# A change to a kernel

A Trainium2 kernel in Tile. Each change is traced through the code before it is run; then its result is given, and at the end why.

## The inputs

From the reference program:

~~~python
D_MODEL = 1024
BATCH = 1
SEQ = 256
DEPTH = 2
MLA_HEADS = 8
MLA_NOPE_DIM = 64
MLA_ROPE_DIM = 32
MLA_V_DIM = 64
MLA_Q_LORA = 256
MLA_KV_LORA = 128
ROPE_THETA = 10000.0
FOX_HEADS = 8
FOX_HEAD_DIM = 64
Q_BLOCK = 128
D_FF = 3584
N_EXPERTS = 8
TOP_K = 2
RMS_EPS = 1e-6
MLA_WIDTH = MLA_HEADS * MLA_V_DIM
FOX_WIDTH = FOX_HEADS * FOX_HEAD_DIM
MLA_QK_DIM = MLA_NOPE_DIM + MLA_ROPE_DIM
IN_WIDTHS = (MLA_Q_LORA, MLA_KV_LORA, MLA_ROPE_DIM, FOX_WIDTH, FOX_WIDTH, FOX_WIDTH, FOX_HEADS, D_MODEL, D_MODEL)
IN_COLS = sum(IN_WIDTHS)
N_DENSE = (DEPTH + 1) // 2
N_MOE = DEPTH // 2
kernel_name = "hybrid_mla_fox_gated_moe_adaln"
_drawn_inputs = setup_inputs
def setup_inputs(seed: int = 0) -> dict:
    key = jax.random.key(seed)
    ks = iter(jax.random.split(key, 40))
    def nrm(shape, scale):
        return jax.random.normal(next(ks), shape, jnp.float32) * scale
    def gain(shape):
        return 1.0 + nrm(shape, 0.02)
    x = nrm((BATCH, SEQ, D_MODEL), 1.0)
    c = nrm((BATCH, D_MODEL), 1.0)
    offsets = jax.random.randint(next(ks), (BATCH, 1), 0, 2048, dtype=jnp.int32)
    positions = offsets + jnp.arange(SEQ, dtype=jnp.int32)[None, :]
    return {
        "x": x,
        "c": c,
        "positions": positions,
        "ada_w": nrm((DEPTH, 2, D_MODEL, 3 * D_MODEL), 0.5 * D_MODEL ** -0.5),
        "ada_b": nrm((DEPTH, 2, 3 * D_MODEL), 0.02),
        "norm_mix_g": gain((DEPTH, D_MODEL)),
        "norm_ffn_g": gain((DEPTH, D_MODEL)),
        "w_in": nrm((DEPTH, D_MODEL, IN_COLS), D_MODEL ** -0.5),
        "b_forget": jax.random.uniform(next(ks), (DEPTH, FOX_HEADS), jnp.float32, 1.0, 4.0),
        "q_norm_g": gain((DEPTH, MLA_Q_LORA)),
        "w_uq": nrm((DEPTH, MLA_Q_LORA, MLA_HEADS * MLA_QK_DIM), MLA_Q_LORA ** -0.5),
        "kv_norm_g": gain((DEPTH, MLA_KV_LORA)),
        "w_ukv": nrm((DEPTH, MLA_KV_LORA, MLA_HEADS * (MLA_NOPE_DIM + MLA_V_DIM)), MLA_KV_LORA ** -0.5),
        "w_branch_mla": nrm((DEPTH, MLA_WIDTH, D_MODEL), MLA_WIDTH ** -0.5),
        "w_branch_fox": nrm((DEPTH, FOX_WIDTH, D_MODEL), FOX_WIDTH ** -0.5),
        "w_out": nrm((DEPTH, D_MODEL, D_MODEL), D_MODEL ** -0.5),
        "dense_w_gate": nrm((N_DENSE, D_MODEL, D_FF), D_MODEL ** -0.5),
        "dense_w_up": nrm((N_DENSE, D_MODEL, D_FF), D_MODEL ** -0.5),
        "dense_w_down": nrm((N_DENSE, D_FF, D_MODEL), D_FF ** -0.5),
        "moe_w_router": nrm((N_MOE, D_MODEL, N_EXPERTS), D_MODEL ** -0.5),
        "moe_w_gate": nrm((N_MOE, N_EXPERTS, D_MODEL, D_FF), D_MODEL ** -0.5),
        "moe_w_up": nrm((N_MOE, N_EXPERTS, D_MODEL, D_FF), D_MODEL ** -0.5),
        "moe_w_down": nrm((N_MOE, N_EXPERTS, D_FF, D_MODEL), D_FF ** -0.5),
        "final_norm_g": gain((D_MODEL,)),
    }
def setup_inputs(seed=0):
    import zlib
    import numpy as np
    out = dict(_drawn_inputs(seed))
    spreads = {}
    factors = {'norm_mix_g': 8.0,
     'norm_ffn_g': 3.563,
     'q_norm_g': 8.0,
     'kv_norm_g': 8.0,
     'final_norm_g': 2.908}
    for name, (base, spread) in spreads.items():
        noise = np.random.default_rng([zlib.crc32(name.encode()), seed]).standard_normal(out[name].shape)
        drawn = base * np.exp(spread * noise) if base else spread * noise
        out[name] = __import__('jax').numpy.asarray(drawn.astype(out[name].dtype))
    for name, factor in factors.items():
        out[name] = (out[name] * factor).astype(out[name].dtype)
    return out
~~~

## The kernel

This version passes the check below. Parts that the changes do not touch are left out, as marked.

~~~python
from contextlib import ExitStack
import concourse.bass as bass
import concourse.tile as tile
from concourse import mybir
from concourse._compat import with_exitstack
F32 = mybir.dt.float32
F32R = mybir.dt.float32r
BF16 = mybir.dt.bfloat16
I32 = mybir.dt.int32
AF = mybir.ActivationFunctionType
OP = mybir.AluOpType
AX = mybir.AxisListType
P = 128
D = 1024
KT = D // P
S = 256
NT = S // P
DEPTH = 2
H = 8
HD = 64
FF = 3584
NE = 8
EPS = 1e-6
NEG = -1e30
TWO_PI = 6.283185307179586
INV_FREQ = [1.0, 0.5623413324356079, 0.3162277638912201, 0.17782793939113617,
# ... lines 27 to 32 left out
MAGIC = 12582912.0
RAW_BUFS = 4
RAWX_BUFS = 3
HL_BUFS = 3
class Unit:
    def __init__(self, parts, zero=None):
        self.parts = parts
        self.zero = zero
class Work:
    def __init__(self, fn):
        self.fn = fn
@with_exitstack
def trunk(
    ctx: ExitStack,
    tc: tile.TileContext,
    x, c, positions, ada_w, ada_b, norm_mix_g, norm_ffn_g, w_in, b_forget,
# ... lines 49 to 52 left out
):
    nc = tc.nc
    PSUM = bass.MemoryType.PSUM
    cst = ctx.enter_context(tc.tile_pool(name="cst", bufs=1))
    wp = ctx.enter_context(tc.tile_pool(name="wp", bufs=1))
    sm = ctx.enter_context(tc.tile_pool(name="sm", bufs=2))
    ps = ctx.enter_context(tc.tile_pool(name="ps", bufs=1, space=PSUM))
    dr = ctx.enter_context(tc.tile_pool(name="dr", bufs=1, space=bass.MemoryType.DRAM))
    def pA():
        return ps.tile([P, 512], F32, tag="A", name="pA", bufs=4)
    def pB():
        return ps.tile([P, 512], F32, tag="B", name="pB", bufs=4)
    mm = nc.tensor.matmul
    act = nc.scalar.activation
    stt = nc.vector.scalar_tensor_tensor
    tt = nc.vector.tensor_tensor
    ts = nc.vector.tensor_scalar
    def bcast_rows(ap, n):
        return bass.AP(tensor=ap.tensor, offset=ap.offset, ap=[[0, P]] + [list(d) for d in ap.ap][-n:])
    class Stream:
        def __init__(self):
            self.chunks = []
            self.items = []
            self.nd = 0
            self.ni = 0
            self.out = []
            self.popped = 0
            self.deferred = []
            self.slots = [(wp, "raw", RAW_BUFS)] * RAW_BUFS
            self.turn = 0
            self.held = []
        def chunk(self, loads, items):
            ch = {"loads": loads, "tile": None}
            self.chunks.append(ch)
            for k, it in enumerate(items):
                self.items.append((ch, it, k == len(items) - 1))
        def dma(self):
            if self.nd >= len(self.chunks):
                return
            if self.nd == 3:
                nc.sync.dma_start(xs, x[0].rearrange("(t p) d -> p t d", p=P))
            ch = self.chunks[self.nd]
            self.nd += 1
            pool, tag, bufs = self.slots[self.turn % len(self.slots)]
            self.turn += 1
            t = pool.tile([P, 2048], F32, tag=tag, name="raw", bufs=bufs)
            ch["tile"] = t
            for dst, src in ch["loads"]:
                nc.sync.dma_start(dst(t), src)
        def prime(self):
            for _ in range(RAW_BUFS):
                self.dma()
        def widen(self, pool, n):
            k = self.turn % len(self.slots)
            self.slots = [(pool, "rawx", n)] * n + self.slots[k:] + self.slots[:k]
            self.turn = 0
            for _ in range(n):
                self.dma()
        def step(self):
            ch, it, last = self.items[self.ni]
            self.ni += 1
            raw = ch["tile"]
            if isinstance(it, Work):
                it.fn(raw)
            else:
                hi = wp.tile([P, 2048], F32R, tag="hi", name="hi", bufs=HL_BUFS)
                lo = wp.tile([P, 2048], F32R, tag="lo", name="lo", bufs=HL_BUFS)
                if it.zero is not None:
                    nc.gpsimd.memset(it.zero(hi).bitcast(F32), 0.0)
                    nc.gpsimd.memset(it.zero(lo).bitcast(F32), 0.0)
                for dst, src in it.parts:
                    act(dst(hi), src(raw), AF.Copy)
                for dst, src in it.parts:
                    tt(dst(lo), src(raw), dst(hi), op=OP.subtract)
                self.out.append((hi, lo))
            if last:
                self.dma()
        def run_deferred(self, force=False):
            rest = []
            for n, fn in self.deferred:
                if force or n <= 0:
                    fn()
                else:
                    rest.append((n - 1, fn))
            self.deferred = rest
        def defer(self, n, fn):
            self.deferred.append((n, fn))
        def hold(self, a, take):
            self.held.append([a, take, None])
        def late_pe(self):
            for h in self.held:
                h[2] = pA()
                mm(h[2], ones, h[0], start=True, stop=True)
        def late_dve(self):
            for a, take, p in self.held:
                take(p)
            self.held = []
        def pop(self):
            self.run_deferred()
            self.popped += 1
            while len(self.out) < self.popped + HL_BUFS - 1 and self.ni < len(self.items):
                self.step()
            return self.out[self.popped - 1]
    W = Stream()
    full = lambda n=2048: (lambda t: t[:, :n])
    grid = lambda n, k=KT, a=0, b=None: (
        lambda t: t[:, :k * n].rearrange("p (k f) -> p k f", f=n)[:, :, a:n if b is None else b])
    rows = lambda w: w.rearrange("(k p) f -> p k f", p=P)
    def chunk_ws(w, a, n=256):
        W.chunk([(grid(n, w.shape[0] // P), rows(w[:, a:a + n]))], [Unit([(full(w.shape[0] // P * n),) * 2])])
    def chunk_wm(w, a):
        for h in range(2):
            W.chunk([(grid(512, 4), rows(w[512 * h:512 * h + 512, a:a + 512]))], [Unit([(full(),) * 2])])
    def chunk_rows(w, r):
        for h in range(2):
            W.chunk([(grid(D, 2), rows(w[r + 256 * h:r + 256 * h + 256, :]))], [Unit([(full(),) * 2])])
    def chunk_in_a(l):
        chunk_ws(w_in[l], 0)
        raw_a = lambda a, b: grid(160, KT, a, b)
        raw_f = lambda t: t[:, KT * 160:KT * 168].rearrange("p (k f) -> p k f", f=8)
        dst = lambda a, b: grid(256, KT, a, b)
        parts = [(dst(0, 128), raw_a(0, 128)), (dst(128, 136), raw_f),
                 (dst(160, 176), raw_a(144, 160)), (dst(176, 192), raw_a(128, 144)),
                 (dst(192, 224), raw_a(128, 160)), (dst(224, 256), raw_a(128, 160))]
        W.chunk([(raw_a(0, 160), rows(w_in[l][:, 256:416])), (raw_f, rows(w_in[l][:, 1952:1960]))],
                [Unit(parts, zero=dst(136, 160))])
    def chunk_lora(l):
        raw_q = lambda a, b: (lambda t: t[:, :1536].rearrange("p (k h f) -> p k h f", k=2, h=H)[:, :, :, a:b])
        dst = lambda a, b: (lambda t: t[:].rearrange("p (k h f) -> p k h f", k=2, h=H)[:, :, :, a:b])
        W.chunk([(grid(768, 2), rows(w_uq[l]))],
                [Unit([(dst(0, 96), raw_q(0, 96)), (dst(96, 112), raw_q(80, 96)), (dst(112, 128), raw_q(64, 80))])])
        W.chunk([(full(1024), w_ukv[l])],
                [Unit([(lambda t, b=b: t[:, b * 512:b * 512 + 512].rearrange("p (h f) -> p h f", f=HD),
                        grid(P, H, b * HD, b * HD + HD)) for b in range(2)])])
    def chunk_ada(l, i, j, fn):
        for h in range(2):
            W.chunk([(grid(512, 4), rows(ada_w[l, i][512 * h:512 * h + 512, j * 512:j * 512 + 512]))],
                    [Work(lambda raw, h=h: fn(raw, h))])
    xp = ctx.enter_context(tc.tile_pool(name="xp", bufs=1))
    ini_cm = tc.tile_pool(name="ini", bufs=1)
    ini = ini_cm.__enter__()
    xs = ini.tile([P, NT, D], F32, name="xs")
    prm = ini.tile([P, P], F32, name="prm")
    prm2 = ini.tile([14, P], F32, name="prm2")
# ... lines 197 to 202 left out
    bfc = cst.tile([8, DEPTH], F32, name="bfc")
    nc.gpsimd.dma_start(bfc, b_forget.rearrange("l h -> h l"))
    posi = cst.tile([P, S], I32, name="posi")
    nc.gpsimd.dma_start(posi, bcast_rows(positions[0], 1))
    jp = cst.tile([P, P], I32, name="jp")
    nc.gpsimd.iota(jp, pattern=[[1, P]], base=0, channel_multiplier=-1)
    ident = cst.tile([P, P], F32, name="ident")
    ts(ident, jp, 0.0, None, op0=OP.is_equal)
    ones = cst.tile([P, P], F32, name="ones")
    nc.vector.memset(ones, 1.0)
    epsc = cst.tile([P, 1], F32, name="epsc")
    nc.vector.memset(epsc, EPS)
    mask3 = cst.tile([P, 3 * P], F32, name="mask3")
# ... lines 216 to 218 left out
    one8 = cst.tile([8, S], F32, name="one8")
    nc.vector.memset(one8, 1.0)
    invr = cst.tile([1, 8, 16], F32, name="invr")
    for j, v in enumerate(INV_FREQ):
        nc.gpsimd.memset(invr[:, :, j:j + 1], v)
    prmc = cst.tile([P, P], F32, name="prmc")
    prmc2 = cst.tile([P, 14], F32, name="prmc2")
# ... lines 226 to 229 left out
    sc = cst.tile([P, KT], F32, name="sc")
    act(sc, prmc2[:, 0:8], AF.Silu)
    nc.scalar.copy(prmc, pt[:, 0:128])
    mod = [[cst.tile([P, 24], F32, name=f"mod{l}{i}") for i in range(2)] for l in range(DEPTH)]
    gsc = [[cst.tile([P, KT], F32, name=f"gsc{l}{i}") for i in range(2)] for l in range(DEPTH)]
    gate_b = {}
    accs = {}
    def ada_acc(raw, h):
        w3 = grid(512, 4)(raw)
        if h == 0:
            accs[0] = sm.tile([P, 512], F32, tag="acc", name="acc")
        a = accs[0]
        for k in range(4):
            s_ = sc[:, 4 * h + k:4 * h + k + 1]
            if h == 0 and k == 0:
                ts(a, w3[:, k, :], s_, None, op0=OP.mult)
            else:
                stt(a, w3[:, k, :], s_, a, op0=OP.mult, op1=OP.add)
        return a
    def ada_cols(l, i, j, a):
        p = pA()
        mm(p, ones, a, start=True, stop=True)
        ada_take(l, i, j, p)
    def ada_take(l, i, j, p):
        for b in range(4):
            junk = sm.tile([P, P], F32, tag="junk", name="junk")
            stt(junk, p[:, b * P:b * P + P], 1.0, ident, op0=OP.mult, op1=OP.mult,
                accum_out=mod[l][i][:, 4 * j + b:4 * j + b + 1])
        s = slice(4 * j, 4 * j + 4)
        pb = 24 * (2 * l + i)
        tt(mod[l][i][:, s], mod[l][i][:, s], prmc[:, pb + 4 * j:pb + 4 * j + 4], op=OP.add)
        if j in (2, 3):
            g0 = (96 if i == 0 else 112) + 8 * l + 4 * (j - 2)
            stt(gsc[l][i][:, 4 * (j - 2):4 * (j - 2) + 4], mod[l][i][:, s], 1.0, prmc[:, g0:g0 + 4],
                op0=OP.add, op1=OP.mult)
    def ada_first(l, i, j):
        def fn(raw, h):
            if h == 0:
                ada_acc(raw, h)
                return
            p = pA()
            w3 = grid(512, 4)(raw)
            for k in range(4):
                mm(p, sc[:, 4 + k:5 + k].to_broadcast([P, P]), w3[:, k, :], start=(k == 0), stop=False)
            mm(p, ones, accs[0], start=False, stop=True)
            ada_take(l, i, j, p)
        return fn
    def ada_fn(l, i, j, n=2):
        def fn(raw, h):
            a = ada_acc(raw, h)
            if h == 1 and n is None:
                W.hold(a, lambda p: ada_take(l, i, j, p))
            elif h == 1:
                W.defer(n, lambda: ada_cols(l, i, j, a))
        return fn
    def ada_bcast_fn(l, i, j):
        def fn(raw, h):
            a = ada_acc(raw, h)
            def take(p):
                o = (j - 4) * 512
                tt(gate_b["g"][:, o:o + 512], p, gate_b["b"][:, o:o + 512], op=OP.add)
            if h == 1:
                W.hold(a, take)
        return fn
    for j in (2, 0, 3, 1):
        chunk_ada(0, 0, j, ada_first(0, 0, j))
    for l in range(DEPTH):
        early = [(0, 0, 4), (0, 0, 5), (0, 1, 2), (0, 1, 3), (0, 1, 0), (0, 1, 1)] if l == 0 else []
        def some():
            if early:
                e = early.pop(0)
                chunk_ada(*e, ada_fn(*e))
        chunk_in_a(l)
        chunk_ws(w_in[l], 416)
# ... lines 304 to 343 left out
    trig = cst.tile([P, 3, S], F32, name="trig")
    sgn = cst.tile([P, 1], F32, name="sgn")
# ... lines 346 to 350 left out
    invc = cst.tile([P, 1], F32, name="invc")
    nc.vector.tensor_copy(invc, pt[:, 0:1])
    def rope_tables(pool):
        ang = pool.tile([P, S], F32, tag="yh0", name="ang")
        kk = pool.tile([P, S], F32, tag="yl0", name="kk")
# ... lines 356 to 365 left out
        tt(kk, kk, kk, op=OP.mult)
# ... lines 367 to 370 left out
    xT = xp.tile([P, KT, S], F32, tag="xT", name="xT")
# ... lines 372 to 379 left out
    hl_cm = tc.tile_pool(name="hl", bufs=1, reuse_waits="tile")
    hl = hl_cm.__enter__()
    class Sums:
        def __init__(self, direct):
            self.direct = direct
            self.t = None
            self.rest = []
        def add(self, k):
            sq = sm.tile([P, S], F32, tag="sq", name="sq", bufs=3)
            act(sq, xT[:, k, :], AF.Square)
            if k in self.direct:
                self.part(sq, k == self.direct[0], False)
            elif self.t is None:
                self.t = sq
            else:
                n = sm.tile([P, S], F32, tag="ssum", name="ssum", bufs=2)
                nc.gpsimd.tensor_tensor(n, self.t, sq, op=OP.add)
                self.t = n
        def part(self, sq, first, last):
            if first:
                self.p = pB()
            for t in range(NT):
                mm(self.p[:, 2 * t:2 * t + 2], sq[:, t * P:t * P + P], ones[:, 0:2], start=first and t == 0,
                   stop=last and t == NT - 1, skip_group_check=True)
    def norm_of(sums, between=None):
        sums.part(sums.t, not sums.direct, True)
        p = sums.p
        if between is not None:
            between()
        v = sm.tile([P, NT], F32, tag="nv", name="nv")
        y = sm.tile([P, NT], F32, tag="ny", name="ny")
        yi = sm.tile([P, NT], I32, tag="nyi", name="nyi")
        a = sm.tile([P, NT], F32, tag="na", name="na")
        ts(v, p[:, 0:4:2], 1.0 / D, EPS, op0=OP.mult, op1=OP.add)
        ts(yi, v[:].bitcast(I32), 1, None, op0=OP.logical_shift_right)
        ts(yi, yi, -1.0, float(0x5f3759df), op0=OP.mult, op1=OP.add)
        cur = yi[:].bitcast(F32)
        for _ in range(3):
            tt(a, cur, cur, op=OP.mult)
            stt(a, a, -0.5, v, op0=OP.mult, op1=OP.mult)
            stt(y, a, 1.5, cur, op0=OP.add, op1=OP.mult)
            cur = y
        dg = sm.tile([P, NT * P], F32, tag="dg", name="dg", bufs=1)
        for t in range(NT):
            ts(dg[:, t * P:t * P + P], ident, y[:, t:t + 1], None, op0=OP.mult)
        mm(p[:, S:2 * S], ones, dg, start=True, stop=True)
        return y, p[:, S:2 * S]
    def rms_of(pool, pss, spans):
        w = spans[-1][1]
        v = pool.tile([P, 512], F32, tag="t1", name="rmv", bufs=1)
        r = pool.tile([P, 512], F32, tag="t0", name="rms", bufs=1)
        y = sm.tile([P, 512], F32, tag="acc", name="rmy")
# ... lines 432 to 435 left out
        tt(y[:, :w], r[:, :w], r[:, :w], op=OP.mult)
        stt(y[:, :w], y[:, :w], -0.5, v[:, :w], op0=OP.mult, op1=OP.mult)
        stt(r[:, :w], y[:, :w], 1.5, r[:, :w], op0=OP.add, op1=OP.mult)
        return r
    def modulate(l, i, pss):
        _, r = norm_of(pss, W.late_pe) if isinstance(pss, Sums) else pss
        hh = hl.tile([P, KT, S], F32R, tag="hh", name="hh")
        hL = hl.tile([P, KT, S], F32R, tag="hl", name="hL")
        for k in range(KT):
            u = sm.tile([P, S], F32, tag="u", name="u", bufs=2)
            stt(u, xT[:, k, :], gsc[l][i][:, k:k + 1], r, op0=OP.mult, op1=OP.mult)
            act(hh[:, k, :], u, AF.Identity, bias=mod[l][i][:, k:k + 1])
            stt(hL[:, k, :], u, mod[l][i][:, k:k + 1], hh[:, k, :], op0=OP.add, op1=OP.subtract)
        W.late_dve()
        return hh, hL
    def ws3(o, wh, wl, xh, xl, start, stop, **kw):
        mm(o, wh, xh, start=start, stop=False, **kw)
        mm(o, wh, xl, start=False, stop=False, **kw)
        mm(o, wl, xh, start=False, stop=stop, **kw)
    def wm3(o, wh, wl, xh, xl, start, stop):
        mm(o, xh, wh, start=start, stop=False)
        mm(o, xh, wl, start=False, stop=False)
        mm(o, xl, wh, start=False, stop=stop)
    def unit_ws(o, u, xh, xl, kts=KT, n=256, m0=0):
        h3 = u[0][:, :kts * n].rearrange("p (k f) -> p k f", f=n)
        l3 = u[1][:, :kts * n].rearrange("p (k f) -> p k f", f=n)
        for m in range(2):
            f = slice((m0 + m) * P, (m0 + m) * P + P)
            for k in range(kts):
                ws3(o[:, m * S:m * S + S], h3[:, k, f], l3[:, k, f], xh[:, k, :], xl[:, k, :], k == 0, k == kts - 1)
    def mixer(l, pss, router=None):
        with tc.tile_pool(name=f"me{l}", bufs=1, reuse_waits="tile") as me, \
                tc.tile_pool(name=f"mx{l}", bufs=1, reuse_waits="tile") as mx, \
                tc.tile_pool(name=f"mw{l}", bufs=2, reuse_waits="tile") as mw:
            hh, hL = modulate(l, 0, pss)
            u0 = W.pop()
            u1 = W.pop()
            p0, p1 = pA(), pA()
            for k in range(KT):
                for pp, u in ((p0, u0), (p1, u1)):
                    h3 = u[0][:].rearrange("p (k f) -> p k f", f=256)
                    l3 = u[1][:].rearrange("p (k f) -> p k f", f=256)
                    for m in range(2):
                        f = slice(m * P, m * P + P)
                        ws3(pp[:, m * S:m * S + S], h3[:, k, f], l3[:, k, f], hh[:, k, :], hL[:, k, :],
                            k == 0 and m == 0, k == KT - 1 and m == 1, skip_group_check=True)
            if l == 0:
                rope_tables(mx)
            lq = mx.tile([P, 3, S], F32, tag="yh1", name="lq")
            act(lq[:, 0:2, :], p0, AF.Square)
            act(lq[:, 2, :], p1[:, 0:S], AF.Square)
            kr = mx.tile([P, 3, S], F32, tag="yl1", name="kr")
# ... lines 488 to 491 left out
            fz = me.tile([P, 4, S], F32, tag="vf", name="fz")
# ... lines 493 to 499 left out
            dcum = dr.tile([8, S], F32, name=f"dcum{l}")
            nc.gpsimd.dma_start(dcum, ncum)
            ncb = me.tile([P, H, S], F32, tag="ncb", name="ncb")
            nc.gpsimd.dma_start(ncb, dcum[:].rearrange("(o h) t -> o h t", o=1).to_broadcast([P, H, S]))
            fqT = me.tile([P, 4, S], F32, tag="fq", name="fqT")
            fkT = me.tile([P, 4, S], F32, tag="fk", name="fkT")
            def f_proj(dst, half, scale):
                p = pA()
                unit_ws(p, W.pop(), hh, hL)
                act(dst[:, 2 * half:2 * half + 2, :], p, AF.Copy, scale=scale)
# ... lines 510 to 516 left out
            lh = mx.tile([P, 3, S], F32R, tag="yh0", name="lh")
            ll = mx.tile([P, 3, S], F32R, tag="yl0", name="ll")
# ... lines 519 to 525 left out
            kT = mx.tile([P, H, S], F32, tag="kT", name="kT")
# ... lines 527 to 530 left out
            ncc = mx.tile([P, NT, 8], F32, tag="ncc", name="ncc")
# ... lines 532 to 534 left out
            qT = mx.tile([P, H, S], F32, tag="qT", name="qT")
# ... lines 536 to 558 left out
            vm = me.tile([P, NT, 512], F32, tag="vm", name="vm")
            vf = me.tile([P, NT, 512], F32, tag="vf", name="vf")
# ... lines 561 to 565 left out
            def d_table(h):
                dm = mw.tile([P, 3 * P], F32, tag="dm", name="dm")
                nc.gpsimd.tensor_scalar(dm[:, 0:P], ncb[:, h, 0:P], ncc[:, 0, h:h + 1], None, op0=OP.subtract)
                nc.gpsimd.tensor_scalar(dm[:, P:], ncb[:, h, :], ncc[:, 1, h:h + 1], None, op0=OP.subtract)
                nc.gpsimd.tensor_tensor(dm, dm, mask3, op=OP.add)
                return dm
            yh = {b: mx.tile([P, 4, S], F32R, tag=f"yh{b}", name="yh") for b in range(2)}
            yl = {b: mx.tile([P, 4, S], F32R, tag=f"yl{b}", name="yl") for b in range(2)}
            sg = {}
            st = {}
            def att_s(i):
# ... lines 577 to 587 left out
                pr_ = mw.tile([P, 3 * P], F32, tag="pr", name="pr", bufs=3)
                mx_ = mw.tile([P, 8], F32, tag="mx", name="mx", bufs=3)
# ... lines 590 to 600 left out
            def att_t(i):
                pr_ = st[i]
                p = pB()
                for a in range(3):
                    nc.tensor.transpose(p[:, a * P:a * P + P], pr_[:, a * P:a * P + P], ident)
                pt_ = mw.tile([P, 3 * P], F32, tag="pt", name="pt", bufs=2)
                nc.scalar.copy(pt_, p[:, 0:3 * P])
                st[i] = pt_
# ... lines 609 to 623 left out
            def filler():
                pv = [pA() for _ in range(NT)]
                for half in range(2):
                    u = W.pop()
                    for t in range(NT):
                        for k in range(4):
                            kk2 = 4 * half + k
                            wm3(pv[t], u[0][:, k * 512:k * 512 + 512], u[1][:, k * 512:k * 512 + 512],
                                hh[:, kk2, t * P:t * P + P], hL[:, kk2, t * P:t * P + P], kk2 == 0, kk2 == KT - 1)
                    if half == 1:
                        for t in range(NT):
                            nc.scalar.copy(vf[:, t, :], pv[t])
                    yield
                for g in range(8):
                    p = pA()
                    unit_ws(p, W.pop(), hh, hL)
                    if g % 4 == 0:
                        sg[g // 4] = mx.tile([P, KT, S], F32, tag=("qT", "kT")[g // 4], name="sg")
                    nc.scalar.copy(sg[g // 4][:, 2 * (g % 4):2 * (g % 4) + 2, :], p)
                    yield
            fill = filler()
# ... lines 645 to 656 left out
            for _ in fill:
                pass
            act(sg[0], sg[0], AF.Sigmoid)
            act(sg[1], sg[1], AF.Sigmoid)
            mh = hl.tile([P, KT, S], F32R, tag="hh", name="mh")
            ml = hl.tile([P, KT, S], F32R, tag="hl", name="ml")
            for half in range(2):
                pp = []
                for b in range(2):
                    u = W.pop()
                    for g in range(2):
                        p = pA()
                        unit_ws(p, u, yh[b], yl[b], kts=4, n=512, m0=2 * g)
                        pp.append(p)
                for g in range(2):
                    m = 4 * half + 2 * g
                    t0 = mw.tile([P, 2, S], F32, tag="t0", name="t0", bufs=1)
                    t1 = mw.tile([P, 2, S], F32, tag="t1", name="t1", bufs=1)
# ... lines 675 to 691 left out
    def dense(pss):
        with tc.tile_pool(name="ff", bufs=2, reuse_waits="tile") as fp:
            hh, hL = modulate(0, 1, pss)
            yp = [pB() for _ in range(4)]
            def down(prev, u, first, last):
                ah, al = prev
                h3 = u[0][:].rearrange("p (a f) -> p a f", f=D)
                l3 = u[1][:].rearrange("p (a f) -> p a f", f=D)
                for a in range(2):
                    for m in range(KT):
                        o = yp[m // 2][:, (m % 2) * S:(m % 2) * S + S]
                        f = slice(m * P, m * P + P)
                        ws3(o, h3[:, a, f], l3[:, a, f], ah[:, a, :], al[:, a, :],
                            first and a == 0 and m % 2 == 0, last and a == 1 and m % 2 == 1, skip_group_check=True)
            q = []
            nd = 0
            for i in range(14):
                pg, pu = pA(), pA()
                unit_ws(pg, W.pop(), hh, hL)
                sl = fp.tile([P, 512], F32, tag="sl", name="sl")
                act(sl, pg, AF.Silu)
                unit_ws(pu, W.pop(), hh, hL)
                tt(sl, sl, pu, op=OP.mult)
                ah = fp.tile([P, 2, S], F32R, tag="ah", name="ah", bufs=4)
                al = fp.tile([P, 2, S], F32R, tag="al", name="al", bufs=4)
                sl3 = sl[:].rearrange("p (a s) -> p a s", a=2)
                act(ah, sl3, AF.Copy)
                tt(al, sl3, ah, op=OP.subtract)
                q.append((ah, al))
                if (i >= 2 and i % 2 == 0) or i == 13:
                    for _ in range(2):
                        down(q.pop(0), W.pop(), nd == 0, nd == 13)
                        nd += 1
            pss2 = Sums((1, 3, 5, 7))
            for m in range(KT):
                stt(xT[:, m, :], yp[m // 2][:, (m % 2) * S:(m % 2) * S + S], mod[0][1][:, 16 + m:17 + m], xT[:, m, :],
                    op0=OP.mult, op1=OP.add)
                pss2.add(m)
            return pss2
    def moe(l, pss):
        with tc.tile_pool(name="ma", bufs=1, reuse_waits="tile") as ma, \
                tc.tile_pool(name="rx", bufs=1, reuse_waits="tile") as rx, \
                tc.tile_pool(name="mo", bufs=1, reuse_waits="tile") as mo, \
                tc.tile_pool(name="mv", bufs=2, reuse_waits="tile") as mv:
            W.widen(rx, RAWX_BUFS)
            rc, r = norm_of(pss, W.late_pe)
            lgs = sm.tile([P, S], F32, tag="acc", name="lgs")
# ... lines 739 to 743 left out
            tb = mo.tile([P, NE], F32, tag="tb", name="tb")
# ... lines 745 to 747 left out
            L = mo.tile([P, NT, NE], F32, tag="L", name="L")
# ... lines 749 to 751 left out
            hT = ma.tile([P, KT, S], F32, tag="hT", name="hT")
            for k in range(KT):
                u = sm.tile([P, S], F32, tag="u", name="u", bufs=2)
# ... lines 755 to 757 left out
            h1 = mo.tile([P, NT, D], F32R, tag="h1", name="h1")
            h2 = mo.tile([P, NT, D], F32R, tag="h2", name="h2")
# ... lines 760 to 767 left out
            acc = ma.tile([P, NT, D], F32, tag="hT", name="acc")
# ... lines 769 to 773 left out
            x2 = xp.tile([P, NT, D], F32, tag="xT", name="x2")
# ... lines 775 to 777 left out
            XG = {}
            OHM = {}
            def onehot(e):
                oh = mv.tile([P, NT, 2 * P], F32R, tag="oh", name="oh")
                for t in range(NT):
                    for a in range(2):
                        ts(oh[:, t, a * P:a * P + P], slot, rank[:, t, e + a:e + a + 1], None, op0=OP.is_equal)
                OHM[e] = oh
            def gather(e):
                oh = OHM[e]
                xh = mv.tile([P, KT, 2 * P], F32R, tag="xh", name="xh", bufs=1)
                xl = mv.tile([P, KT, 2 * P], F32R, tag="xl", name="xl", bufs=1)
                XG[e] = (xh, xl)
                for g in range(4):
                    p = pA()
                    for a in range(2):
                        k = 2 * g + a
                        n = 0
                        for t in range(NT):
                            for hp in (h1, h2):
                                mm(p[:, a * S:a * S + S], hp[:, t, k * P:k * P + P], oh[:, t, :],
                                   start=(n == 0), stop=(n == 3))
                                n += 1
                    act(xh[:, 2 * g:2 * g + 2, :], p, AF.Copy)
                    tt(xl[:, 2 * g:2 * g + 2, :], p[:].rearrange("p (a s) -> p a s", a=2), xh[:, 2 * g:2 * g + 2, :],
                       op=OP.subtract)
            OHT = {}
            def onehot_t(e):
                oh = OHM[e - e % 2]
                a = e % 2
                p = pB()
                for t in range(NT):
                    mm(p[:, 0:S], oh[:, t, a * P:a * P + P], idr[:, P - t * P:P - t * P + S],
                       start=(t == 0), stop=(t == NT - 1))
                o = mv.tile([P, S], F32R, tag="oht", name="oht")
                act(o, p[:, 0:S], AF.Copy)
                OHT[e] = o
            def scatter(e, yh, yl):
                o = OHT.pop(e)
                for t in range(NT):
                    for g in range(2):
                        f = slice(g * 512, g * 512 + 512)
                        p = pB()
                        mm(p, o[:, t * P:t * P + P], yh[:, f], start=True, stop=False)
                        mm(p, o[:, t * P:t * P + P], yl[:, f], start=False, stop=True)
                        if e == 0:
                            ts(acc[:, t, f], p, comb[:, t, e:e + 1], None, op0=OP.mult)
                        else:
                            stt(acc[:, t, f], p, comb[:, t, e:e + 1], acc[:, t, f], op0=OP.mult, op1=OP.add)
            tasks = []
            Y = {}
            def proj(p, e):
                xh, xl = XG[e - e % 2]
                o = (e % 2) * P
                for half in range(2):
                    u = W.pop()
                    for k in range(4):
                        kk2 = 4 * half + k
                        wm3(p, u[0][:, k * 512:k * 512 + 512], u[1][:, k * 512:k * 512 + 512],
                            xh[:, kk2, o:o + P], xl[:, kk2, o:o + P], kk2 == 0, kk2 == KT - 1)
            def trans(a):
                p = pB()
                for k in range(4):
                    nc.tensor.transpose(p[:, k * P:k * P + P], a[:, k * P:k * P + P], ident)
                ah = mv.tile([P, 4, P], F32R, tag="ath", name="ath")
                al = mv.tile([P, 4, P], F32R, tag="atl", name="atl")
                act(ah, p, AF.Copy)
                tt(al, p[:].rearrange("p (a s) -> p a s", a=4), ah, op=OP.subtract)
                return ah, al
            def down(e, j, at):
# ... lines 848 to 850 left out
                for half in range(2):
                    u = W.pop()
                    for k in range(2):
                        f = 2 * half + k
                        for g in range(2):
                            w0 = k * D + g * 512
                            wm3(Y[e][g], u[0][:, w0:w0 + 512], u[1][:, w0:w0 + 512], ah[:, f, :], al[:, f, :],
                                j == 0 and f == 0, j == 6 and f == 3)
                if j == 6:
                    yh = ma.tile([P, D], F32R, tag="yh", name="yh")
                    yl = ma.tile([P, D], F32R, tag="yl", name="yl")
                    for g in range(2):
                        f = slice(g * 512, g * 512 + 512)
                        act(yh[:, f], Y[e][g], AF.Copy)
                        tt(yl[:, f], Y[e][g], yh[:, f], op=OP.subtract)
                    Y[e] = (yh, yl)
            onehot(0)
            gather(0)
            prev = None
            for e in range(NE):
                for j in range(7):
                    pg = pA()
                    proj(pg, e)
                    at = None
                    if prev is not None:
                        at = trans(prev[2])
                    sl = sm.tile([P, 512], F32, tag="acc", name="sl")
# ... lines 878 to 886 left out
                    prev = (e, j, sl)
                    if j == 0 and e > 0:
                        onehot_t(e - 1)
                    if j == 1 and e > 0:
                        scatter(e - 1, *Y.pop(e - 1))
            at = trans(prev[2])
            onehot_t(NE - 1)
            down(prev[0], prev[1], at)
            scatter(NE - 1, *Y.pop(NE - 1))
            overflow(ma, mo, mv, h1, h2, acc)
            gfin = mv.tile([P, D], F32, tag="xh", name="gfin", bufs=1)
            nc.scalar.dma_start(gfin, bcast_rows(final_norm_g, 1))
            fs = mo.tile([P, 4], F32, tag="fs", name="fs")
            for t in range(NT):
                tt(acc[:, t, :], acc[:, t, :], gate_b["g"], op=OP.mult)
                tt(acc[:, t, :], acc[:, t, :], x2[:, t, :], op=OP.add)
                act(x2[:, t, :], acc[:, t, :], AF.Square, accum_out=fs[:, t:t + 1])
            act(fs[:, 2:4], fs[:, 0:2], AF.Sqrt, bias=epsc, scale=1.0 / D)
            nc.vector.reciprocal(fs[:, 2:4], fs[:, 2:4])
            for t in range(NT):
                stt(acc[:, t, :], acc[:, t, :], fs[:, 2 + t:3 + t], gfin, op0=OP.mult, op1=OP.mult)
                nc.sync.dma_start(out[0, t * P:t * P + P, :], acc[:, t, :])
    rank = cst.tile([P, NT, NE], F32, name="rank")
    comb = cst.tile([P, NT, NE], F32, name="comb")
    ovf = cst.tile([1, 1], I32, name="ovf")
    slot = cst.tile([P, P], F32, name="slot")
    nc.gpsimd.iota(slot, pattern=[[1, P]], base=0, channel_multiplier=0, allow_small_or_imprecise_dtypes=True)
    eio = cst.tile([P, NT, NE], F32, name="eio")
    nc.gpsimd.iota(eio, pattern=[[0, NT], [1, NE]], base=0, channel_multiplier=0,
                   allow_small_or_imprecise_dtypes=True)
    idr = cst.tile([P, 3 * P], F32R, name="idr")
    nc.gpsimd.memset(idr[:].bitcast(F32), 0.0)
    nc.scalar.activation(idr[:, P:2 * P], ident, AF.Copy)
    tri = cst.tile([P, P], BF16, name="tri")
    ts(tri, jp, 0.0, None, op0=OP.is_gt)
    onb = cst.tile([P, P], BF16, name="onb")
    nc.vector.memset(onb, 1.0)
    wr = cst.tile([P, KT, NE], F32, name="wr")
    nc.scalar.dma_start(wr, moe_w_router[0].rearrange("(k p) e -> p k e", p=P))
    gate_b["g"] = cst.tile([P, D], F32, name="gateb")
    gate_b["b"] = gate_b["g"]
    nc.scalar.dma_start(gate_b["g"], bcast_rows(ada_b[1, 1, 2 * D:3 * D], 1))
    def routing(mo, L):
        tag = lambda n: mo.tile([P, NT, NE], F32, tag=n, name=n)
        m = mo.tile([P, NT, 4], F32, tag="rm", name="rm")
# ... lines 932 to 952 left out
        msk = mo.tile([P, NT, NE], BF16, tag="msk", name="msk")
        tt(msk, sel[0], sel[1], op=OP.add)
# ... lines 955 to 962 left out
        tt(comb, sel[0], bc(2), op=OP.mult)
        a = tag("rd")
        tt(a, sel[1], bc(3), op=OP.mult)
        tt(comb, comb, a, op=OP.add)
        ts(a, msk, -1000.0, 1000.0, op0=OP.mult, op1=OP.add)
        tt(rank, a, p[:, 0:16].rearrange("p (t e) -> p t e", t=NT), op=OP.add)
    def overflow(ma, mo, mv, h1, h2, acc):
        cnt = nc.values_load(ovf[0:1, 0:1], min_val=0, max_val=S)
        with tc.If(cnt > P):
            with tc.For_i(0, NE, 1) as i:
# ... lines 973 to 975 left out
                def weights(src, k):
                    t = wp.tile([P, 2048], F32, tag="raw", name="raw", bufs=RAW_BUFS)
                    nc.sync.dma_start(t[:].rearrange("p (k f) -> p k f", k=k), rows(src))
                    hi = wp.tile([P, 2048], F32R, tag="hi", name="hi", bufs=HL_BUFS)
                    lo = wp.tile([P, 2048], F32R, tag="lo", name="lo", bufs=HL_BUFS)
                    act(hi, t, AF.Copy)
                    tt(lo, t, hi, op=OP.subtract)
                    return hi, lo
                oh = mv.tile([P, NT, 2 * P], F32R, tag="oh", name="oh")
                rk = mo.tile([P, NT], F32, tag="rk", name="rk")
# ... lines 986 to 988 left out
                xh = mv.tile([P, KT, 2 * P], F32R, tag="xh", name="xh", bufs=1)
                xl = mv.tile([P, KT, 2 * P], F32R, tag="xl", name="xl", bufs=1)
# ... lines 991 to 1002 left out
                oht = mv.tile([P, S], F32R, tag="oht", name="oht")
                act(oht, p[:, 0:S], AF.Copy)
                y = [pB() for _ in range(2)]
                for j in range(7):
# ... lines 1007 to 1016 left out
                    sl = sm.tile([P, 512], F32, tag="acc", name="sl")
# ... lines 1018 to 1022 left out
                    ah = mv.tile([P, 4, P], F32R, tag="ath", name="ath")
                    al = mv.tile([P, 4, P], F32R, tag="atl", name="atl")
# ... lines 1025 to 1035 left out
                yh = ma.tile([P, D], F32R, tag="yh", name="yh")
                yl = ma.tile([P, D], F32R, tag="yl", name="yl")
# ... lines 1038 to 1041 left out
                for t in range(NT):
                    for g in range(2):
                        f = slice(g * 512, g * 512 + 512)
                        p = pB()
                        mm(p, oht[:, t * P:t * P + P], yh[:, f], start=True, stop=False)
                        mm(p, oht[:, t * P:t * P + P], yl[:, f], start=False, stop=True)
                        stt(acc[:, t, f], p, comb[:, t, 0:1], acc[:, t, f], op0=OP.mult, op1=OP.add)
                for tab in (rank, comb):
                    mvd = mo.tile([P, NT, NE], F32, tag="mvd", name="mvd")
# ... lines 1051 to 1056 left out
    for _ in range(8):
        W.step()
    pss = mixer(0, pss)
    pss = dense(pss)
    rl = []
    def router(k):
        if k == 0:
            rl.append(pB())
        u = sm.tile([P, S], F32, tag="u", name="u", bufs=2)
        ts(u, xT[:, k, :], gsc[1][1][:, k:k + 1], None, op0=OP.mult)
        mm(rl[0][0:8, 0:S], wr[:, k, :], u, start=(k == 0), stop=(k == KT - 1))
    pss = mixer(1, pss, router)
    hl_cm.__exit__(None, None, None)
    moe(1, pss)
_INS = ['x', 'c', 'positions', 'ada_w', 'ada_b', 'norm_mix_g', 'norm_ffn_g', 'w_in', 'b_forget', 'q_norm_g', 'w_uq',
        'kv_norm_g', 'w_ukv', 'w_branch_mla', 'w_branch_fox', 'w_out', 'dense_w_gate', 'dense_w_up', 'dense_w_down',
        'moe_w_router', 'moe_w_gate', 'moe_w_up', 'moe_w_down', 'final_norm_g']
_OUTS = [((1, 256, 1024), 'float32')]
def kernel(**inputs):
    import numpy as _np
    import concourse.bacc as _bacc
    import concourse.tile as _tile
    from concourse import mybir as _mybir
    from concourse.bass_utils import run_bass_kernel_spmd as _run
    nc = _bacc.Bacc("TRN2", target_bir_lowering=False, num_devices=1)
    arrays, args = {}, []
    for name in _INS:
        a = _np.ascontiguousarray(inputs[name])
        arrays[f"in_{name}_dram"] = a
        args.append(nc.dram_tensor(f"in_{name}_dram", a.shape, _mybir.dt.from_np(a.dtype), kind="ExternalInput").ap())
    for i, (shape, dtype) in enumerate(_OUTS):
        dt = _mybir.dt.from_np(_np.dtype(dtype))
        args.append(nc.dram_tensor(f"out_{i}_dram", shape, dt, kind="ExternalOutput").ap())
# ... lines 1090 to 1095 left out
~~~

## The check

Each version is built for the chip and then run in the instruction-level simulator with its race detector on. The run must end, and the outputs must be finite and agree with the reference within bounds. A version can fail by a data race, a semaphore race, a deadlock, NaN or inf, wrong values, a read of memory that it has not written, or a refusal by the build. The simulator fills memory that was never written with NaN and refuses most reads of bytes that still belong to an earlier tile. Tile gives a tile its slot at its first write; tiles of one tag take their slots in the order in which the code first writes them, while other ready work may be reordered; a deadlock over slots is found when the kernel is built.

## Change 1, to the kernel above

~~~diff
--- before.py
+++ after.py
@@ -33,7 +33,12 @@
 MAGIC = 12582912.0
 RAW_BUFS = 4
 RAWX_BUFS = 3
+GK = 1
 HL_BUFS = 3
+DBG = None
+def dbg(name, ap):
+    if DBG is not None:
+        DBG(name, ap)
 class Unit:
     def __init__(self, parts, zero=None):
         self.parts = parts
@@ -81,6 +86,7 @@
             self.slots = [(wp, "raw", RAW_BUFS)] * RAW_BUFS
             self.turn = 0
             self.held = []
+            self.gates = []
         def chunk(self, loads, items):
             ch = {"loads": loads, "tile": None}
             self.chunks.append(ch)
@@ -89,7 +95,7 @@
         def dma(self):
             if self.nd >= len(self.chunks):
                 return
-            if self.nd == 3:
+            if self.nd == 0:
                 nc.sync.dma_start(xs, x[0].rearrange("(t p) d -> p t d", p=P))
             ch = self.chunks[self.nd]
             self.nd += 1
@@ -109,6 +115,11 @@
             for _ in range(n):
                 self.dma()
         def step(self):
+            with ExitStack() as order:
+                for ins in self.gates:
+                    order.enter_context(tc.issue_after(ins))
+                self.step_()
+        def step_(self):
             ch, it, last = self.items[self.ni]
             self.ni += 1
             raw = ch["tile"]
@@ -137,14 +148,14 @@
             self.deferred = rest
         def defer(self, n, fn):
             self.deferred.append((n, fn))
-        def hold(self, a, take):
-            self.held.append([a, take, None])
+        def hold(self, a, take, prod):
+            self.held.append([a, take, None, prod])
         def late_pe(self):
             for h in self.held:
                 h[2] = pA()
-                mm(h[2], ones, h[0], start=True, stop=True)
+                h[3](h[2], h[0])
         def late_dve(self):
-            for a, take, p in self.held:
+            for a, take, p, _ in self.held:
                 take(p)
             self.held = []
         def pop(self):
@@ -246,18 +257,18 @@
             else:
                 stt(a, w3[:, k, :], s_, a, op0=OP.mult, op1=OP.add)
         return a
+    def ada_sum(p, a, start=True):
+        for b in range(4):
+            mm(p[:, b:b + 1], a[:, b * P:b * P + P], ones[:, 0:1], start=start and b == 0, stop=b == 3,
+               skip_group_check=True)
     def ada_cols(l, i, j, a):
         p = pA()
-        mm(p, ones, a, start=True, stop=True)
+        ada_sum(p, a)
         ada_take(l, i, j, p)
     def ada_take(l, i, j, p):
-        for b in range(4):
-            junk = sm.tile([P, P], F32, tag="junk", name="junk")
-            stt(junk, p[:, b * P:b * P + P], 1.0, ident, op0=OP.mult, op1=OP.mult,
-                accum_out=mod[l][i][:, 4 * j + b:4 * j + b + 1])
         s = slice(4 * j, 4 * j + 4)
         pb = 24 * (2 * l + i)
-        tt(mod[l][i][:, s], mod[l][i][:, s], prmc[:, pb + 4 * j:pb + 4 * j + 4], op=OP.add)
+        tt(mod[l][i][:, s], p[:, 0:4], prmc[:, pb + 4 * j:pb + 4 * j + 4], op=OP.add)
         if j in (2, 3):
             g0 = (96 if i == 0 else 112) + 8 * l + 4 * (j - 2)
             stt(gsc[l][i][:, 4 * (j - 2):4 * (j - 2) + 4], mod[l][i][:, s], 1.0, prmc[:, g0:g0 + 4],
@@ -270,15 +281,17 @@
             p = pA()
             w3 = grid(512, 4)(raw)
             for k in range(4):
-                mm(p, sc[:, 4 + k:5 + k].to_broadcast([P, P]), w3[:, k, :], start=(k == 0), stop=False)
-            mm(p, ones, accs[0], start=False, stop=True)
+                for b in range(4):
+                    mm(p[:, b:b + 1], w3[:, k, b * P:b * P + P], sc[:, 4 + k:5 + k], start=(k == 0 and b == 0),
+                       stop=False, skip_group_check=True)
+            ada_sum(p, accs[0], start=False)
             ada_take(l, i, j, p)
         return fn
     def ada_fn(l, i, j, n=2):
         def fn(raw, h):
             a = ada_acc(raw, h)
             if h == 1 and n is None:
-                W.hold(a, lambda p: ada_take(l, i, j, p))
+                W.hold(a, lambda p: ada_take(l, i, j, p), ada_sum)
             elif h == 1:
                 W.defer(n, lambda: ada_cols(l, i, j, a))
         return fn
@@ -289,9 +302,9 @@
                 o = (j - 4) * 512
                 tt(gate_b["g"][:, o:o + 512], p, gate_b["b"][:, o:o + 512], op=OP.add)
             if h == 1:
-                W.hold(a, take)
+                W.hold(a, take, lambda p, a_: mm(p, ones, a_, start=True, stop=True))
         return fn
-    for j in (2, 0, 3, 1):
+    for j in (2, 0):
         chunk_ada(0, 0, j, ada_first(0, 0, j))
     for l in range(DEPTH):
         early = [(0, 0, 4), (0, 0, 5), (0, 1, 2), (0, 1, 3), (0, 1, 0), (0, 1, 1)] if l == 0 else []
@@ -300,6 +313,9 @@
                 e = early.pop(0)
                 chunk_ada(*e, ada_fn(*e))
         chunk_in_a(l)
+        if l == 0:
+            for j in (3, 1):
+                chunk_ada(0, 0, j, ada_first(0, 0, j))
         chunk_ws(w_in[l], 416)
         some()
         chunk_ws(w_in[l], 672)
@@ -444,8 +460,10 @@
         for k in range(KT):
             u = sm.tile([P, S], F32, tag="u", name="u", bufs=2)
             stt(u, xT[:, k, :], gsc[l][i][:, k:k + 1], r, op0=OP.mult, op1=OP.mult)
-            act(hh[:, k, :], u, AF.Identity, bias=mod[l][i][:, k:k + 1])
-            stt(hL[:, k, :], u, mod[l][i][:, k:k + 1], hh[:, k, :], op0=OP.add, op1=OP.subtract)
+            a = act(hh[:, k, :], u, AF.Identity, bias=mod[l][i][:, k:k + 1])
+            v = stt(hL[:, k, :], u, mod[l][i][:, k:k + 1], hh[:, k, :], op0=OP.add, op1=OP.subtract)
+            if k == GK:
+                W.gates = [a.ins, v.ins]
         W.late_dve()
         return hh, hL
     def ws3(o, wh, wl, xh, xl, start, stop, **kw):
@@ -468,6 +486,8 @@
                 tc.tile_pool(name=f"mx{l}", bufs=1, reuse_waits="tile") as mx, \
                 tc.tile_pool(name=f"mw{l}", bufs=2, reuse_waits="tile") as mw:
             hh, hL = modulate(l, 0, pss)
+            dbg(f"hh{l}", hh)
+            dbg(f"hL{l}", hL)
             u0 = W.pop()
             u1 = W.pop()
             p0, p1 = pA(), pA()
@@ -641,6 +661,13 @@
                         sg[g // 4] = mx.tile([P, KT, S], F32, tag=("qT", "kT")[g // 4], name="sg")
                     nc.scalar.copy(sg[g // 4][:, 2 * (g % 4):2 * (g % 4) + 2, :], p)
                     yield
+            if l == 0:
+                dbg("qT", qT)
+                dbg("kT", kT)
+                dbg("vm", vm)
+                dbg("ncc", ncc)
+                dbg("fqT", fqT)
+                dbg("ncb", ncb)
             fill = filler()
             n_att = 2 * H
             done = 0
@@ -658,6 +685,10 @@
                 pass
             act(sg[0], sg[0], AF.Sigmoid)
             act(sg[1], sg[1], AF.Sigmoid)
+            if l == 0:
+                for b in range(2):
+                    dbg(f"yh{b}", yh[b])
+                    dbg(f"sg{b}", sg[b])
             mh = hl.tile([P, KT, S], F32R, tag="hh", name="mh")
             ml = hl.tile([P, KT, S], F32R, tag="hl", name="ml")
             for half in range(2):
@@ -864,8 +895,15 @@
                         act(yh[:, f], Y[e][g], AF.Copy)
                         tt(yl[:, f], Y[e][g], yh[:, f], op=OP.subtract)
                     Y[e] = (yh, yl)
+            dbg("rank", rank)
+            dbg("comb", comb)
+            dbg("L", L)
+            dbg("hT", hT)
             onehot(0)
             gather(0)
+            dbg("xh", XG[0][0])
+            dbg("xl", XG[0][1])
+            dbg("oh", OHM[0])
             prev = None
             for e in range(NE):
                 for j in range(7):
@@ -896,6 +934,9 @@
             overflow(ma, mo, mv, h1, h2, acc)
             gfin = mv.tile([P, D], F32, tag="xh", name="gfin", bufs=1)
             nc.scalar.dma_start(gfin, bcast_rows(final_norm_g, 1))
+            dbg("acc", acc)
+            dbg("x2", x2)
+            dbg("gb", gate_b["g"])
             fs = mo.tile([P, 4], F32, tag="fs", name="fs")
             for t in range(NT):
                 tt(acc[:, t, :], acc[:, t, :], gate_b["g"], op=OP.mult)
@@ -1054,10 +1095,15 @@
     for k in range(KT):
         pss.add(k)
     pss = norm_of(pss)
-    for _ in range(8):
+    for _ in range(4):
         W.step()
+    dbg("xT0", xT)
+    dbg("mod00", mod[0][0][:, 0:16])
+    dbg("gsc00", gsc[0][0])
     pss = mixer(0, pss)
+    dbg("xT1", xT)
     pss = dense(pss)
+    dbg("xT2", xT)
     rl = []
     def router(k):
         if k == 0:
@@ -1066,6 +1112,7 @@
         ts(u, xT[:, k, :], gsc[1][1][:, k:k + 1], None, op0=OP.mult)
         mm(rl[0][0:8, 0:S], wr[:, k, :], u, start=(k == 0), stop=(k == KT - 1))
     pss = mixer(1, pss, router)
+    dbg("xT3", xT)
     hl_cm.__exit__(None, None, None)
     moe(1, pss)
 _INS = ['x', 'c', 'positions', 'ada_w', 'ada_b', 'norm_mix_g', 'norm_ffn_g', 'w_in', 'b_forget', 'q_norm_g', 'w_uq',
~~~

### Trace

1. The diff, hunk by hunk.
 - Constants: `GK = 1`, `DBG = None`, and `dbg`, which returns at once while `DBG` is None.
 - `Stream`: `gates` list; the `xs` load moves from `nd == 3` to `nd == 0`; `step` wraps `step_` in `tc.issue_after` for each gate; `hold` takes a producer.
 - `ada_sum`: four `[P,1]` columns of a tag-A PSUM tile replace one 512-wide product. `ada_take` loses the `junk`/`accum_out` loop and reads `p[:, 0:4]`.
 - `ada_first`: sixteen one-column matmuls, then `ada_sum(start=False)`.
 - Chunk order: `(2, 0)` first, then `chunk_in_a(0)`, then `(3, 1)`.
 - `modulate`: sets `W.gates` at `k == GK`.
 - `range(8)` steps become `range(4)`. The `dbg` calls are scattered through the rest.

2. `dbg` calls. With `DBG = None` nothing is emitted. The names passed (`ncb`, `XG[0][0]`, `mod[0][0][:, 0:16]`) are only Python expressions and emit no access. Inert.

3. The `xs` load. `xs` is created by `ini.tile` before any `dma()` that could reach it. Both counts 0 and 3 fall inside `prime`, which calls `dma` four times, provided `prime` comes after that line. The old condition was met in the same four calls, so `xs` must already have existed there. The destination is the whole tile and the instruction writes the same bytes. Only queue position changes.

4. Is `ada_sum` right arithmetically? `mm(p[:, b:b+1], a[:, b*P:b*P+P], ones[:, 0:1])` computes `a_b.T @ 1`, so output partition m holds the sum over partitions of `a[:, b*128+m]`. The old code put that sum on every partition and picked the diagonal with `ident`. The result is the same `[P,1]` column. Shapes: lhsT 128x128, rhs 128x1, out 128x1, all F32.

5. Do the accumulation bits hold? For b = 0 `start=True` clears the 2 KiB bank's bits; for b = 1, 2, 3 `start` is False and the bits of columns 1 to 3 are clear, so they overwrite. The Trainium skill's page on PSUM names this idiom: `first_mm` only on the first matmul in the bank, with later groups in disjoint columns. In `ada_first`, k=0,b=0 starts; k=0,b=1..3 overwrite; k=1..3 add; `ada_sum(start=False)` adds the four sums of `accs[0]`. Each column gets five additions in all. Correct.

6. Stationary and moving operands in `ada_first`: `w3[:, k, b*P:b*P+P]` gives 128x128 and `sc[:, 4+k:5+k]` gives 128x1. The sum runs over the row index on partitions, which matches the old broadcast form. `ada_take` has one PSUM input, `p[:, 0:4]`, and `prmc` in SBUF; one PSUM tensor input is allowed on VectorE.

7. `hold` and its takers. `late_pe` calls `h[3](h[2], h[0])`; `ada_sum(p, a)` and the lambda `(p, a_)` both match. `late_dve` unpacks four fields. `ada_bcast_fn` keeps the full 512-wide product, which its `take` needs. Consistent.

8. Gates. They name instructions already traced in `modulate`, and only later-traced instructions are held, on ScalarE and VectorE. Could that close a cycle? The gated work is later in program order than the gate, and the gate instructions need `u`, `gsc` and `mod` from earlier. No edge runs backwards through these printed lines.

9. Order of items now. `chunk_ada` makes two chunks of one `Work` each. Items are: 0,1 = j=2 (h=0,1); 2,3 = j=0; 4,5 = the two units of `chunk_in_a(0)`; 6,7 = j=3; 8,9 = j=1; 10 = `chunk_ws(w_in[0], 416)`.

10. What has been written before `mixer(0, pss)`? `for _ in range(4): W.step()` runs items 0 to 3. Item 1 runs `ada_take(0,0,2,p)`: `mod[0][0][:, 8:12]` and `gsc[0][0][:, 0:4]`. Item 3 runs `ada_take(0,0,0,p)`: `mod[0][0][:, 0:4]`. Columns `gsc[0][0][:, 4:8]` come from j=3 (item 7) and `mod[0][0][:, 4:8]` from j=1 (item 9). The old eight steps ran precisely the eight `Work` items, so all four writes came first.

11. Does anything in `modulate(0, 0, pss)` step the stream? `pss` is the tuple from `norm_of`, so `late_pe` is not called. The loop body has two `stt`, one `act` and the assignment of `W.gates`; there is no `step` or `pop`. By hand: k=0 reads `gsc[:, 0:1]` and `mod[:, 0:1]`, written. k=3 reads column 3 of each, written. k=4 reads `gsc[0][0][:, 4:5]`, which no earlier instruction wrote. k=7 reads column 7, likewise.

12. When do items 7 and 9 run? The first `W.pop()` in `mixer` follows `modulate`: `popped` = 1, and the loop steps until `len(self.out)` is 3, which runs items 4 to 10. The writes of `gsc[:, 4:8]` and `mod[:, 4:8]` are therefore traced after the reads. Tile takes dependencies from traced order, so they become write-after-read and must wait. `issue_after` also holds the steps behind k=1. Could reordering rescue the values? No, since the recorded order puts the read first.

13. Could an unprinted line step the stream earlier? Some lines of `trunk` between the pools and `mixer` are left out, so this cannot be read directly; the printed stepping before `mixer` is the loop of four, and the old count of eight equals the eight `Work` items exactly.

14. What do the reads return? `gsc[0][0]` and `mod[0][0]` are `cst` tiles with their own names, never another tile's bytes. Unwritten columns hold the NaN fill. `stt(u, xT[:, 4, :], gsc[..][:, 4:5], r)` makes all of `u` NaN, then `hh[:, 4, :]` and `hL[:, 4, :]`, and every w_in projection sums over k=4..7, so NaN spreads everywhere.

15. Weighing. The operand rewrites, PSUM flags and gates close. The one fault is certain on every schedule: half of the layer-0 modulation columns are read before their writers are traced. The cause is an unwritten read; with the columns lying inside already allocated tiles, it should be met as NaN at `modulate` rather than as a stale-tile refusal. Forecast: failure by NaN, with the unwritten-memory report as the near alternative.

Verdict before the run: it produces NaN or inf (chance of passing: 4 in 100).

### Result

The version read memory that it had not written, or went out of bounds.

~~~text
RuntimeError: Attempt to read data for sbuf tensor gsc00_132 (id: 25) accessed memory that's uninitialized
~~~

## Trying a fix

Steps 10 and 11 found this fault. The message's gsc00 is gsc[0][0], whose columns 4 to 7 wait for item 7; mod[0][0] columns 4 to 7 likewise wait for item 9. Ten steps run items 0 to 9, so both writers precede the reads while the new chunk order stays.

~~~diff
--- before.py
+++ after.py
@@ -1096,5 +1096,5 @@
         pss.add(k)
     pss = norm_of(pss)
-    for _ in range(4):
+    for _ in range(10):
         W.step()
     dbg("xT0", xT)
~~~

Items 0 to 9 contain all eight Work items and both units of chunk_in_a(0), so modulate reads complete columns. The two units take two of three hi and lo slots; the first pop then runs item 10 and reaches the same three outputs as before. No pool grows. The first ten steps carry no gates. The remaining risk is a value error or race later in the run that the early stop hid, which weighs little. Chance of passing: 88 in 100.

The patched version passed the check.

The pass confirms that ten steps write every column that the first `modulate` call reads; the patched version was not run on a chip. The patch cures the fault. It gives up part of the change: items 4 to 9 now come before `modulate`, outside the gates. Stepping six items between k=3 and k=4, in `modulate(0, 0, pss)` alone, would also trace both writers before the reads; that was not run. "all eight Work items" should read the eight from `ada_first`; later modulation chunks are `Work` too. No run tested the other hunks alone.

## Why change 1 failed

The deciding rule comes from the check: a version can fail by a read of memory that no earlier write filled. That the writes come later is read from the code. Before the change, `range(8)` matched a queue whose first eight items were exactly the four modulation column blocks. A chip would be harmed too: it would use whatever bytes lay there, since the code never writes them first (not run).

The trace in hindsight. The cause was reached, but the forecast kind was not: the run was refused as an uninitialized read, which the trace had named as the near alternative. Steps 10 to 12 decided it; their counts hold on recount.

Step 15 is false: "should be met as NaN at `modulate`"; the simulator refused the read itself. Step 14's "NaN spreads everywhere" was never reached.

Step 5 is false: "five additions in all"; each column gets five contributions, the first of which overwrites, so four additions.

Steps 3 and 13 rested on left-out lines; the result settles 13, since no unseen step came to the rescue, and the patched version, which keeps the moved `xs` load, passed, which bears out 3. The patched version passing shows no fault in the simulator from the gates and PSUM columns, though neither was tested alone.

To carry over. When a change reorders a work queue or edits a fixed count of steps run ahead, list the items by index and check that every column read before the next pop is written by an item inside that count or by other code traced before the read; an unwritten read like this one, of an `stt` operand, is refused at the read itself.
